# A change to a kernel

A Trainium2 kernel in raw Bass. Each change is traced through the code before it is run; then its result is given, and at the end why.

## The inputs

From the reference program:

~~~python
D_MODEL = 1024
BATCH = 1
SEQ = 512
DEPTH = 2
CHUNK = 64
N_EVEN = (DEPTH + 1) // 2
N_ODD = DEPTH // 2
EPS = 1e-6
LN_EPS = 1e-5
ROPE_THETA = 10000.0
CONV_DIM = D_MODEL
CONV_WIDTH = 31
RWKV_HEAD = 64
RWKV_HEADS = D_MODEL // RWKV_HEAD
RWKV_DIM = RWKV_HEADS * RWKV_HEAD
LORA_DIM = 64
GN_EPS = 64e-5
ATT_HEADS = 16
ATT_HEAD_DIM = 128
ATT_DIM = ATT_HEADS * ATT_HEAD_DIM
IDX_HEADS = 8
IDX_HEAD_DIM = 64
TOPK_MAX = 256
Q_BLOCK = 128
EVEN_SIZES = (CONV_DIM, CONV_DIM, CONV_DIM,
              RWKV_DIM, RWKV_DIM, RWKV_DIM,
              LORA_DIM, LORA_DIM, RWKV_DIM)
EVEN_COLS = sum(EVEN_SIZES)
EVEN_OUT = CONV_DIM + RWKV_DIM
ODD_SIZES = (ATT_DIM, ATT_HEAD_DIM, ATT_HEAD_DIM,
             IDX_HEADS * IDX_HEAD_DIM, IDX_HEAD_DIM, IDX_HEADS,
             ATT_DIM)
ODD_COLS = sum(ODD_SIZES)
N_MIXERS = 2
N_LRU_LAYERS = (DEPTH + 1) // 2
N_FOX_LAYERS = DEPTH // 2
LRU_WIDTH = 1536
LRU_BLOCKS = 12
LRU_BLOCK_W = LRU_WIDTH // LRU_BLOCKS
CONV_WIDTH_2 = 4
def setup_inputs(seed=0):
    out = dict(first_inputs(seed))
    for name, value in second_inputs(seed + 1).items():
        if name != "x":
            out[name + "_2"] = value
    return out
def setup_inputs(seed=0):
    import zlib
    import numpy as np
    out = dict(_drawn_inputs(seed))
    spreads = {}
    factors = {'rwkv_mu_lora': 3.111, 'rwkv_w_up': 4.76, 'lru_ba_2': 35.212, 'lru_bx_2': 8.0}
    for name, (base, spread) in spreads.items():
        noise = np.random.default_rng([zlib.crc32(name.encode()), seed]).standard_normal(out[name].shape)
        drawn = base * np.exp(spread * noise) if base else spread * noise
        out[name] = __import__('jax').numpy.asarray(drawn.astype(out[name].dtype))
    for name, factor in factors.items():
        out[name] = (out[name] * factor).astype(out[name].dtype)
    return out
~~~

## The kernel

This version passes the check below. Parts that the changes do not touch are left out, as marked.

~~~python
from collections import deque
from contextlib import ExitStack
import numpy as np
from concourse import mybir
ALU = mybir.AluOpType
ACT = mybir.ActivationFunctionType
F32 = mybir.dt.float32
F32R = mybir.dt.float32r
I32 = mybir.dt.int32
P = 128
T = 512
D = 1024
# ... lines 13 to 18 left out
CH = 64
# ... lines 20 to 127 left out
class Kernel:
# ... lines 129 to 213 left out
    def even_buffers(self, scope):
# ... lines 215 to 219 left out
        with ExitStack() as inner:
            sb = lambda name, shape: self.sb(name, shape, scope=inner)
# ... lines 222 to 225 left out
            self.K, self.B, self.V = ([sb(f"{n}{i}", [P, NCH, CH]) for i in range(2)] for n in "KBV")
            self.carry = [sb(f"carry{i}", [P, NCH]) for i in range(2)]
            self.mids = sb("mids", [P, NCH])
            self.MM = [sb(f"MM{h}", [P, TT, 3, CH]) for h in range(2)]
            self.NN = sb("N", [P, 2, TT, CH])
            self.PT = sb("PT", [P, 2, TT, CH])
            self.W = [sb(f"W{i}", [P, 2, TT, CH]) for i in range(4)]
            self.inner = sb("inner", [P, 2 * TT * KB])
            self.turned = {n: sb(f"{n}_t", [P, TT, P]) for n in "AVKB"}
            self.PA = sb("PA", [P, 2, TT, CH])
            self.Z = sb("Z", [P, TT, P])
            self.Gm = sb("G", [P, 2, TT, CH])
            self.S = sb("S", [P, 2, TT, CH])
            self.padded = [sb(f"padded{i}", [P, TAPS - 1 + T]) for i in range(2)]
        with ExitStack() as inner:
            self.even_out = self.out_buffers(2 * DT, inner)
            self.rotary_buffers(inner)
# ... lines 243 to 252 left out
    def odd_buffers(self, scope):
# ... lines 254 to 272 left out
        with ExitStack() as inner:
            self.odd_out = self.out_buffers(AH, inner)
    def lru_buffers(self, scope):
        self.Y = self.sb("lru_y", [P, LT, T], scope=scope)
        with ExitStack() as inner:
            sb = lambda name, shape: self.sb(name, shape, scope=inner)
            self.gates_w = sb("lru_gates_w", [P, 2, LRU])
            self.lru_padded = [sb(f"lru_padded{i}", [P, LTAPS - 1 + T]) for i in range(3)]
            self.lru_tmp = [{n: sb(f"lru_{n}{i}", [P, T]) for n in ("xc", "gate", "r", "i", "decay", "root")}
                            for i in range(2)]
            pairs, sq = self.out_buffers(LT, inner)
            self.lru_out = pairs[LT // 2:] + pairs[:LT // 2], sq
    def fox_buffers(self, scope):
        self.G = self.sb("fox_gate", [P, DT, T], scope=scope)
        with ExitStack() as inner:
            sb = lambda name, shape: self.sb(name, shape, scope=inner)
# ... lines 289 to 297 left out
        with ExitStack() as inner:
            self.fox_out = self.out_buffers(DT, inner)
# ... lines 300 to 581 left out
def start_tensor(k, e):
    need, did = k.links("tensor")
    key = ("even", 6 * DT)
    block = k.acc.take(("activated", "v_copy", "lora"))
# ... lines 586 to 796 left out
    def split(i):
        own_high(e, need, did, s, i, pairs, src, [*src_ready(i), *(free(i) if free else k.ended(stage))])
    def blocks():
        yield 0.0
        if begun:
            round_ahead(k, e, need, did, k.nth[(name, *out_order()[0])] + NSPLIT)
        for i in range(early, n - 1):
            split(i)
        for b, (cb, part) in enumerate(out_order()):
            if (cb, part) == (0, 1):
                yield 2.0
                split(n - 1)
            yield b + 0.99
            if (cb, part) == (DT - 1, 1):
                square_scalar(k, e, need, did, nxt, cb, [("made", "x", s, cb)], sq, both=bool(gain))
            round_ahead(k, e, need, did, k.nth[name, cb, part] + NSPLIT)
            if (cb, part) == (DT - 1, 0):
                for w in need(("multiplied", "spread", s)):
                    e.wait_ge(*w)
                e.activation(k.rms[:, 0, :], k.ones[:, 0:TT], ACT.Sqrt).then_inc(*did("activated", "sqrt_ready", s))
            if cb and part == (cb < DT - 1):
                square_scalar(k, e, need, did, nxt, cb - 1, [("made", "x", s, cb - 1), ("vecs_in",)], sq, both=bool(gain))
                if gain:
                    square_scalar(k, e, need, did, nxt, cb - 1, [], sq, 1, gain(cb - 1), True)
    merge(*last, *beside, blocks())
def out_vector(k, e, need, did, s, name, pairs, src, src_ready, sq, nxt, stage, x_ready, gate=None, gate_ready=None,
               last=(), beside=(), both=False, early=0, free=None):
    n = len(pairs)
    def split(i):
        own_low(e, need, did, s, i, pairs, src, free(i) if free else k.ended(stage))
    def squares(i):
        square_vector(k, e, need, did, nxt, i, sq, both=both)
        if both:
            square_vector(k, e, need, did, nxt, i, sq, 1, True)
    def blocks():
        yield 0.0
        for i in range(early, n - 1):
            if own_rest(s, i)[0] == "made":
                split(i)
        for b, (cb, part) in enumerate(out_order()):
            if (cb, part) == (0, 1):
                yield 2.0
                if own_rest(s, n - 1)[0] == "made":
                    split(n - 1)
            yield b + 0.99
            if (cb, part) == (DT - 1, 0):
                squares(cb - 1)
            if part == 0:
                continue
            xs = k.x[:, cb, :]
            for w in need(("projected", (name, cb, 1)), *x_ready(cb), gate_ready):
                e.wait_ge(*w)
            if gate is None:
                e.tensor_tensor(xs, k.bank.get((name, cb)), xs, ALU.add).then_inc(*did("made", "x", s, cb))
            else:
                e.scalar_tensor_tensor(xs, k.bank.get((name, cb)), gate(cb), xs, ALU.mult, ALU.add).then_inc(
                    *did("made", "x", s, cb))
            if 1 < cb < DT - 1:
                squares(cb - 1)
    merge(*last, *beside, blocks())
def out_gpsimd(k, e, need, did, s, name, pairs, src, src_ready, stage, last=(), early=0, free=None, begun=False):
    n = len(pairs)
    def split(i):
        own_low(e, need, did, s, i, pairs, src, free(i) if free else k.ended(stage))
    def blocks():
        yield 0.0
        if begun:
            rest_ahead(k, e, need, did, k.nth[(name, *out_order()[0])] + NSPLIT)
        for i in range(early, n - 1):
            if own_rest(s, i)[0] == "pooled":
                split(i)
        for b, (cb, part) in enumerate(out_order()):
            if (cb, part) == (0, 1):
                yield 2.0
                if own_rest(s, n - 1)[0] == "pooled":
                    split(n - 1)
            yield b + 0.99
            rest_ahead(k, e, need, did, k.nth[name, cb, part] + NSPLIT)
    merge(*last, blocks())
FIRST_ORDER = {
# ... lines 877 to 920 stand in the diff
        cg37 cg40 cg41 cg42 cg43 cg44 cg45 cg46 cg47 cg50 cg51 cg52 cg53 cg54 cg55 cg56 cg57 cg60 cg61 cg62 cg63 cg64
        cg65 cg66 cg67 cg70 cg71 cg72 cg73 cg74 cg75 cg76 cg77 out00 out01 out02 out03 out04 out05 out06 out07
        out10 out11 out12 out13 out14 out15 out16 out17""",
    "vector": """
        tV ada0 mm0 mm1 N N_t val_done' tap25' ada1 ada2 ada3 f_norm tap26' tap27' tB tap28' tap29' tap30' sq1
        f_out tap0 tap1 sq2 sq2p tap2 tap3 tap4 tap5 sq3p tap6 tap7 tap8 tap9 tap10 tap11 sq4 turn0 merge0 tap12 tap13
        tap14 tap15 tap16 turn1 cg_done0 tap17 tap18 tap19 merge1 PAt tap20 tap21 tap22 tap23 tap24 cg_done1 G C
        chain1 chain2 tap25 tap26 tap27 tap28 tap29 tap30 chain3 chain4 chain5 chain6 U centre0 centre1 centre2
        centre3 centre4 centre5 centre6 cg_done2 centre7 ln0 ln1 f_norm^ cg_done3 f_out^ ln2 ln_out0 ln3 ln_out1 cg_done4
# ... lines 930 to 936 stand in the diff
        yb_hi6 cg_done7 yb_hi7 wcg70 wcg71""",
    "gpsimd": """
        inner wgate0' wgate1' below wgate0 wgate1 wcg00 wcg01 wcg10 wcg11 wcg20 wcg21 wcg30 wcg31 wcg40
        wcg41 wcg50 wcg51 wcg60 wcg61 wcg70 wcg71"""}
def token(label):
    return label if isinstance(label, str) else "".join(token(part) if isinstance(part, (str, tuple)) else str(part)
                                                        for part in label)
class Times:
    def __init__(self, engine, p):
        self.p = p
        self.first, self.order, self.last = ({t: i / len(names) for i, t in enumerate(names)} for names in (
            table[engine].split() for table in (FIRST_ORDER, ORDER, LAST_ORDER)))
    def __getitem__(self, label):
        name = token(label)
        if self.p == DT:
            return DT - 1 + self.last[name + "^"]
        early = name + "^" * (self.p + 1)
        if early in self.first:
            return 2 * self.first[early] - 1
        for late in range(3):
            key = name + "'" * late
            at = self.p + late
            table = self.last if at >= DT - 1 else self.order
            if key in table:
                return min(at, DT - 1) + table[key]
        assert False, (self.p, label)
def block_times(at, name):
    return [at[name, i] for i in range(DT)]
def even_key(name, q):
    return ("even", {"k": 4 * DT, "r": 3 * DT, "v": 5 * DT, "glu": DT, "val": 0, "gate": 6 * DT + 1, "cg": 2 * DT}[name] + q)
def conv_gate_buffers(k):
    return [flat(k.AR[0][:, 0, :, :]), flat(k.AR[0][:, 1, :, :]), flat(k.K[0][:, :, :]), flat(k.B[0][:, :, :]), flat(k.V[0][:, :, :])]
def by_parity(w):
    return w[:, :, :, :].rearrange("p h (c s) t -> p (h c) s t", s=2)
def even_tensor(k, e):
    need, did = k.links("tensor")
    h = h_ready("even")
    def block(key, until, times):
        taken = k.acc.take(until)
        k.bank[key] = taken[0]
        return project(k, e, need, did, key, taken, k.H, h, times)
    def alone(name, lhsT, rhs, until, *ready):
        bank, free = k.work.take(until)
        k.bank[name] = bank
        for w in need(*free, *ready):
            e.wait_ge(*w)
        e.matmul(bank[:, :], lhsT, rhs, start=True, stop=True, skip_group_check=True).then_inc(*did("multiplied", *name))
    def products(q, at):
        cols = slice(q * P, (q + 1) * P)
        yield at["w_up"]
        alone(("w_up", q), k.lora_up[0:LORA, cols], k.squares[0:LORA, 0, :], ("activated", "decay", q),
              ("lora_up_in",), ("activated", "lora", 0))
        alone(("a_up", q), k.lora_up[LORA:P, cols], k.squares[LORA:P, 0, :], ("activated", "rate", q),
              ("activated", "lora", 1))
        yield at["kk_sum"]
        alone(("kk_sum", q), k.head_ones[:, :], k.tables[:, 2, :], ("activated", "kk_root", q), ("activated", "kk_sq", q))
        yield at["bonus_sum"]
        alone(("bonus_sum", q), k.head_ones[:, :], k.shifted["r"][:, 1:], ("made", "bonus", q), ("made", "rk", q))
    def blocks(q, at):
        yield from block(even_key("k", q), ("activated", "k_copy", q), block_times(at, "k"))
        yield from block(even_key("r", q), ("activated", "r_copy", q), block_times(at, "r"))
        yield from block(even_key("v", q), ("activated", "v_copy", q), block_times(at, "v"))
        yield from block(even_key("glu", q), ("activated", "glu", q), block_times(at, "glu"))
        yield from block(even_key("val", q), ("made", "val", q), block_times(at, "val"))
    def gate(p, at):
        yield from block(even_key("gate", p), ("activated", "gate", p), block_times(at, "gate"))
    def finish(p, at):
        yield at["f_sum2"]
        alone(("f_sum2", p), k.head_ones[:, :], k.post[1][:, :], ("activated", "f_root", p), ("activated", "f_square", p))
    def banks(name, p, n, *until):
        taken = [k.work.take(u) for u in (until * n if len(until) == 1 else until)]
        for i, (bank, _) in enumerate(taken):
            k.bank[name, p, i] = bank
        return [t[0] for t in taken], [f for t in taken for f in t[1]]
    def wait(*steps):
        for w in need(*steps):
            e.wait_ge(*w)
    def mul(out, lhsT, rhs, start=True, stop=True):
        return e.matmul(out, lhsT, rhs, start=start, stop=stop, skip_group_check=True)
    def at_chunk(c):
# ... lines 1017 to 1026 left out
    def turns(p, at):
        i, V_t = p % 2, k.turned["V"]
        two = lambda ap: ap.rearrange("p c t -> p (c t)")
        for name, until, src in (("A", "activated", lambda c: k.AR[i][:, 0, 2 * c:2 * c + 2, :]),
                                 ("V", "made", lambda c: k.V[i][:, 2 * c:2 * c + 2, :]),
# ... lines 1032 to 1035 left out
            wait(*free, *{"A": [("made", "A", p)], "V": [("activated", "V", p)], "K": [("made", "K", p)],
                          "B": [("made", "B", p)]}[name])
            for c in range(TT):
                if name == "V":
# ... lines 1040 to 1043 left out
            if name == "V":
                yield at["Z"]
                by_token("Z", p, ("activated", "Z", p), lambda c, h, gs: k.MM[h][gs, c, 0, :], V_t, ("made", "tV", p),
# ... lines 1047 to 1055 left out
    def solve(p, at):
        i, w = p % 2, k.W
        A_t, V_t, K_t, B_t = (k.turned[n] for n in "AVKB")
        U0, U, PAt = (by_rows(v) for v in w[1:])
        MM, PT, PA, G, S, AR, K, B = k.MM, k.PT, k.PA, k.Gm, k.S, k.AR[i], k.K[i], k.B[i]
        N, N_t, below, N2, N2_t, N4, N4_t, N8, inner = solve_buffers(k)
# ... lines 1062 to 1075 left out
        yield at["N"]
        taken = [k.work.take(("activated", "N", p, h)) for h in range(2)]
        for h, (bank, free) in enumerate(taken):
            k.bank["N", p, h] = bank
# ... lines 1080 to 1088 left out
        m.then_inc(*did("multiplied", "N", p))
        yield at["sq1"]
        quarters("sq1", p, N_t, N, [("activated", "sq1", p)], ("made", "N_t", p))
        yield at["sq2"]
        quarters("sq2", p, N2_t, N2, [("activated", "sq2", p)], ("activated", "sq1", p), ("made", "sq1", p))
        yield at["sq2p"]
        quarters("sq2p", p, N2, inner, [("made", "sq2p", p)], ("pooled", "inner", p))
        yield at["sq3"]
        quarters("sq3", p, N4_t, N4, [("activated", "sq3", p)], ("activated", "sq2", p), ("made", "sq2", p))
        yield at["sq3p"]
        quarters("sq3p", p, N4, inner, [("made", "sq3p", p)], ("made", "sq2p", p))
        yield at["sq4"]
        quarters("sq4p", p, N8, inner, [("made", "sq4p", p)], ("activated", "sq3", p), ("made", "sq3p", p))
        yield at["off0"]
        quarters("off0", p, below, inner, [("activated", "off0", p)], ("pooled", "below", p), ("made", "sq4p", p))
        yield at["merge0"]
        quarters("merge0", p, N_t, N, [("made", "merge0", p)], ("made", "turn0", p), ("activated", "off0", p))
        yield at["off1"]
        bank, free = k.work.take(("activated", "off1", p, 0), ("activated", "off1", p, 1))
        k.bank["off1", p, 0] = bank
        wait(*free, ("made", "merge0", p), ("activated", "N", p, 1))
        for n in range(2 * TT):
            h, c = divmod(n, TT)
            for g in range(2):
                m = mul(bank[QUARTERS[2 * g], n * KB:(n + 1) * KB], k.NN[QUARTERS[2 * g + 1], h, c, 0:KB],
                        inner[QUARTERS[2 * g + 1], n * KB:(n + 1) * KB])
        m.then_inc(*did("multiplied", "off1", p))
        yield at["merge1"]
        bank, free = k.work.take(("made", "merge1", p))
        k.bank["merge1", p, 0] = bank
        wait(*free, ("made", "turn1", p), ("activated", "off1", p, 0), ("activated", "off1", p, 1))
# ... lines 1120 to 1123 left out
        m.then_inc(*did("multiplied", "merge1", p))
        inverse = ("made", "merge1", p)
        wait(("activated", "upper", p))
        yield at["PAt"]
        by_token("PAt", p, ("made", "PAt", p), lambda c, h, gs: PT[gs, h, c, :], A_t, ("activated", "tA", p), inverse)
        yield at["U0"]
        by_token("U0", p, ("activated", "U0", p), lambda c, h, gs: PT[gs, h, c, :], k.Z, ("activated", "Z", p), inverse)
        yield at["PA"]
        bank, free = banks("PA", p, 2, ("activated", "PA", p, 0), ("activated", "PA", p, 1))
        wait(*free, ("activated", "tA", p), inverse)
        for c, g, gs, h, hs in by_head:
            m = mul(bank[g][hs, at_chunk(c)], A_t[gs, c, hs], PT[gs, h, c, :])
        m.then_inc(*did("multiplied", "PA", p))
        yield at["G"]
        bank, free = banks("G", p, 2, ("made", "G", p, 0), ("made", "G", p, 1))
        wait(*free, ("made", "PAt", p), ("made", "tB", p))
        for c, g, gs, h, hs in by_head:
            if 0 < 2 * c + g < NCH - 1:
                m = mul(bank[g][hs, at_chunk(c)], PAt[gs, c, hs], B_t[gs, c, hs])
        m.then_inc(*did("multiplied", "G", p))
        yield at["C"]
        bank, free = banks("C", p, 2, ("made", "C", p, 0), ("made", "C", p, 1))
        wait(*free, ("activated", "tK", p), ("made", "tV", p))
# ... lines 1147 to 1149 left out
        wait(("activated", "U0", p), ("made", "tB", p))
        for c, g, gs, h, hs in by_head:
            if 2 * c + g < NCH - 1:
                m = mul(bank[g][hs, at_chunk(c)], B_t[gs, c, hs], U0[gs, c, hs], False, True)
        m.then_inc(*did("multiplied", "C", p))
        for j in range(1, NCH - 1):
# ... lines 1156 to 1158 left out
            wait(*free, ("made", "G", p, 0), ("made", "G", p, 1), ("made", "C", p, 1) if j == 1 else ("made", "S", p, j - 1))
            for h, hs in HEADS:
                m = mul(bank[hs, at_chunk(j)], G[hs, j % 2, j // 2, :], state(j, hs))
# ... lines 1162 to 1164 left out
        wait(*free, ("activated", "PA", p, 1), ("made", "S", p, NCH - 2))
        for c, g, gs, h, hs in by_head:
            m = mul(bank[h][gs, at_chunk(c)], PA[hs, g, c, :], state(2 * c + g, hs))
        m.then_inc(*did("multiplied", "U", p))
        yield at["Y"]
        y, free = banks("y", p, 2, ("activated", "t1", p, 0), ("activated", "t1", p, 1))
# ... lines 1171 to 1219 left out
def solve_buffers(k):
    N, N_t, N2, N2_t, N4, N4_t, N8, below = (w[:, s, :, :].rearrange("p c t -> p (c t)") for w in k.W for s in range(2))
    return N, N_t, below, N2, N2_t, N4, N4_t, N8, k.inner[:, :]
# ... lines 1223 to 1226 left out
def even_vector(k, e):
    need, did = k.links("vector")
    t0, t1, t2, rate, diff = (k.tables[:, i, :] for i in range(5))
    sg, cum, ex, kk, sq, gl = t0, t1, t2, t1, t2, t0
# ... lines 1231 to 1237 left out
    def prepare(q, at):
        i = q % 2
        vv = lambda n: k.vec("rwkv_vec", n * DT + q)
        AR, K, B = k.AR[i], k.K[i], k.B[i]
        gone = [("multiplied", "solved", q - 2), ("made", "S", q - 2, NCH - 2)] if q > 1 else []
        yield at["cum"]
        ready(("activated", "decay", q))
        e.tensor_scalar(sg, sg, 0.5, 0.5, ALU.mult, ALU.add).then_inc(*did("made", "decay", q))
        ready(("made", "decay", q), ("pooled", "masks"), *([("made", "B", q - 1), ("activated", "kk_sq", q - 1)] if q else []))
# ... lines 1247 to 1249 left out
        yield at["powers"]
        ready(("made", "cum", q), *([("made", "kk_norm", q - 1), ("multiplied", "kk_sum", q - 1)] if q else []))
        e.tensor_tensor(e3, c3, mid.to_broadcast([P, NCH, CH]), ALU.subtract).then_inc(*did("made", "powers", q))
        yield at["carry"]
        ready(("activated", "up_to", q), ("activated", "mids", q), *gone)
        e.tensor_tensor(k.carry[i][:, 0:NCH - 1], AR[:, 1, 0:NCH - 1, CH - 1], k.mids[:, 1:], ALU.mult).then_inc(
            *did("made", "carry", q))
        kz, rz, vz = (k.shifted[n][:, 1:] for n in "krv")
        yield at["k_lerp"]
        lerp("k", q, k.vec("mu_rkv", DT + q))
        yield at["kk_norm"]
        ready(("activated", "kk_root", q), ("made", "k_lerp", q), ("activated", "mids", q), ("made", "powers", q))
        e.scalar_tensor_tensor(kk, kz, vv(2), sq, ALU.mult, ALU.mult).then_inc(*did("made", "kk_norm", q))
        yield at["A"]
        ready(("made", "kk_norm", q), ("activated", "before", q))
        e.scalar_tensor_tensor(AR[:, 0, :, :], chunks(kk), -1.0, AR[:, 0, :, :], ALU.mult, ALU.mult).then_inc(
            *did("made", "A", q))
        ready(("activated", "rate", q), ("made", "A", q))
        e.scalar_tensor_tensor(kk, rate, 1.0, kk, ALU.add, ALU.mult).then_inc(*did("made", "kk_rate", q))
# ... lines 1269 to 1272 left out
        e.tensor_scalar(rate, rate, k.half_k_a[:, q:q + 1], k.keep[:, q:q + 1], ALU.mult, ALU.add).then_inc(*did("made", "k_rate", q))
        ready(("made", "k_rate", q))
        e.tensor_tensor(kz, kz, rate, ALU.mult).then_inc(*did("made", "k", q))
# ... lines 1276 to 1280 left out
        ready(("made", "r_lerp", q), ("activated", "up_to", q), ("made", "carry", q))
# ... lines 1282 to 1287 left out
        yield at["V"]
# ... lines 1289 to 1310 left out
    def finish(p, at):
        a, b = k.post[0][:, :], k.post[1][:, :]
        yield at["f_norm"]
        ready(("activated", "f_root", p), ("activated", "f_square", p))
        e.scalar_tensor_tensor(a, a, k.vec("rwkv_vec", 4 * DT + p), b, ALU.mult, ALU.mult).then_inc(*did("made", "f_norm", p))
        yield at["f_out"]
# ... lines 1317 to 1330 left out
    def solve(p, at):
        w, PT, MM, PA, G, S = k.W, k.PT, k.MM, k.PA, k.Gm, k.S
        N, N_t, below, N2, N2_t, N4, N4_t, N8, inner = solve_buffers(k)
# ... lines 1334 to 1343 left out
        yield at["N"]
        for h in range(2):
            ready(("multiplied", "N", p), ("pooled", "masks"))
            e.tensor_tensor(squares_of(N)[:, h * TT:(h + 1) * TT, :], chunks(got("N", p, h)[:, 0:TT * CH])[:, :, KB:],
                            k.within16[:, :].unsqueeze(1).to_broadcast([P, TT, KB]), ALU.mult).then_inc(*did("made", "N", p, h))
# ... lines 1349 to 1352 left out
        def add(label, *steps):
            yield at[label[:3] if label == "sq4p" else label]
            ready(("multiplied", label, p), *steps)
            e.tensor_tensor(inner, got(label, p)[:, 0:2 * TT * KB], inner, ALU.add).then_inc(*did("made", label, p))
        yield from turn(N_t, N, "N_t", ("made", "N", p, 0), ("made", "N", p, 1))
        yield from turn(N2_t, N2, "sq1", ("activated", "sq1", p))
        yield from turn(N4_t, N4, "sq2", ("activated", "sq2", p))
        yield from add("sq2p", ("pooled", "inner", p))
        yield from add("sq3p", ("made", "sq2p", p))
        yield from add("sq4p", ("made", "sq3p", p))
        yield from turn(N_t, inner, "turn0", ("made", "sq4p", p))
        yield from add("merge0", ("made", "sq4p", p))
        yield from turn(N2_t, inner, "turn1", ("made", "merge0", p))
        yield at["merge1"]
        ready(("multiplied", "merge1", p))
        e.tensor_copy(PT[:, :, :, KB:].rearrange("p h c t -> p (h c) t"), squares_of(got("merge1", p)[:, 0:2 * TT * KB])).then_inc(
            *did("made", "merge1", p))
        U0, U, PAt = (by_rows(v) for v in w[1:])
        yield at["PAt"]
        ready(("multiplied", "PAt", p))
        e.tensor_copy(PAt, tiles(got("PAt", p))).then_inc(*did("made", "PAt", p))
        yield at["G"]
        for g in range(2):
            a, b = (1, TT) if g == 0 else (0, TT - 1)
            ready(("multiplied", "G", p))
            e.tensor_tensor(G[:, g, a:b, :], chunks(got("G", p, g)[:, a * CH:b * CH]), every(k.ident64, b - a), ALU.add).then_inc(
                *did("made", "G", p, g))
        yield at["C"]
        carry = k.carry[i]
        for g in range(2):
            n = TT - g
            ready(("multiplied", "C", p), ("made", "carry", p))
            e.tensor_tensor(S[:, g, 0:n, :], chunks(got("C", p, g)[:, 0:n * CH]),
                            carry[:, g:NCH - 1:2].unsqueeze(2).to_broadcast([P, n, CH]), ALU.mult).then_inc(
                *did("made", "C", p, g))
        for j in range(1, NCH - 1):
            yield at["chain", j]
            s = S[:, j % 2, j // 2, :]
            ready(("multiplied", "chain", p, j), ("made", "C", p, 1))
            e.scalar_tensor_tensor(s, got("chain", p)[:, j * CH:(j + 1) * CH], carry[:, j:j + 1], s, ALU.mult, ALU.add).then_inc(
                *did("made", "S", p, j))
        yield at["U"]
        for h, hs in HEADS:
            ready(("multiplied", "U", p), ("activated", "U0", p))
            e.tensor_tensor(U[:, :, hs], chunks(got("U", p, h)[:, 0:TT * CH]), U0[:, :, hs], ALU.add).then_inc(
# ... lines 1398 to 1454 left out
def even_scalar(k, e):
    need, did = k.links("scalar")
    t0, t1, t2, rate, diff = (k.tables[:, i, :] for i in range(5))
    sg, cum, ex, kk, sq, gl = t0, t1, t2, t1, t2, t0
# ... lines 1459 to 1466 left out
    def inverse_root(buf, q):
        e.activation(buf, k.bank.get(("kk_sum", q)), ACT.Relu, bias=k.minus_least).then_inc(*did("activated", "kk_over", q))
# ... lines 1469 to 1471 left out
        e.activation(buf, buf, ACT.Exp, scale=-0.5).then_inc(*did("activated", "kk_root", q))
    def prepare(q, at):
        i = q % 2
        AR, K, V = k.AR[i], k.K[i], k.V[i]
        gone = [("multiplied", "solved", q - 2), ("made", "S", q - 2, NCH - 2)] if q > 1 else []
        e3 = chunks(ex)
        yield at["decay"]
        ready(("multiplied", "w_up", q), ("made", "half_bias", 0), *([("pooled", "prior", q - 1), ("made", "val", q - 1)] if q else []))
        e.activation(sg, k.bank.get(("w_up", q)), ACT.Tanh, bias=k.half_bias[:, q:q + 1], scale=0.5).then_inc(
            *did("activated", "decay", q))
        yield at["powers"]
        ready(("made", "cum", q), ("made", "carry", q - 1) if q else None)
        e.activation(k.mids[:, :], chunks(cum)[:, :, CH // 2 - 1], ACT.Exp, scale=-DECAY).then_inc(*did("activated", "mids", q))
        ready(("made", "powers", q), *gone)
        e.activation(AR[:, 1, :, :], e3, ACT.Exp, scale=-DECAY).then_inc(*did("activated", "up_to", q))
        e.activation(K[:, :, :], e3, ACT.Exp, scale=DECAY).then_inc(*did("activated", "over", q))
        yield at["before"]
        ready(("pooled", "prior", q))
        e.activation(AR[:, 0, :, :], e3, ACT.Exp, scale=-DECAY).then_inc(*did("activated", "before", q))
        yield at["rate"]
        ready(("multiplied", "a_up", q), ("made", "k", q - 1) if q else None)
        e.activation(rate, k.bank.get(("a_up", q)), ACT.Tanh, bias=k.half_bias[:, DT + q:DT + q + 1], scale=0.5).then_inc(
            *did("activated", "rate", q))
        yield at["k_copy"]
        copy("k", q, even_key("k", q), ("made", "rk", q - 1) if q else ("pooled", "shifted"))
        yield at["kk_sq"]
        ready(("made", "k_lerp", q), ("activated", "before", q))
        e.activation(sq, k.shifted["k"][:, 1:], ACT.Square, scale=k.vec("rwkv_vec", 2 * DT + q)).then_inc(
            *did("activated", "kk_sq", q))
        yield at["kk_root"]
        ready(("multiplied", "kk_sum", q))
        inverse_root(sq, q)
        yield at["r_copy"]
        copy("r", q, even_key("r", q), ("multiplied", "bonus_sum", q - 1) if q else ("pooled", "shifted"))
        yield at["v_copy"]
        copy("v", q, even_key("v", q), *([("activated", "V", q - 1), ("made", "bonus", q - 1)] if q else
                                         [("activated", "lora", 0), ("activated", "lora", 1)]))
        yield at["V"]
        ready(("made", "v_lerp", q), ("multiplied", "solved", q - 2) if q > 1 else None)
        e.activation(flat(V[:, :, :]), k.shifted["v"][:, 1:], ACT.Copy).then_inc(*did("activated", "V", q))
    def glu(q, at):
        yield at["glu_done"]
        ready(("projected", even_key("glu", q)), ("pooled", "prior", q))
        e.activation(gl, k.bank.get(even_key("glu", q)), ACT.Tanh, scale=0.5).then_inc(*did("activated", "glu", q))
    def gate(p, at):
        yield at["gate_done"]
        ready(("projected", even_key("gate", p)), ("made", "yb", p - 1) if p else None)
        e.activation(k.rwkv_gate, k.bank.get(even_key("gate", p)), ACT.Silu).then_inc(*did("activated", "gate", p))
    def finish(p, at):
        b = k.post[1][:, :]
        yield at["f_square"]
        ready(("activated", "t1", p, 1), ("made", "f_norm", p - 1) if p else None)
        e.activation(b, k.post[0][:, :], ACT.Square).then_inc(*did("activated", "f_square", p))
        yield at["f_log"]
        ready(("multiplied", "f_sum2", p), ("pooled", "constants"))
        e.activation(b, k.bank.get(("f_sum2", p)), ACT.Ln, bias=k.gn_eps, scale=1.0 / RH).then_inc(
            *did("activated", "f_log", p))
        yield at["f_root"]
        ready(("activated", "f_log", p))
        e.activation(b, b, ACT.Exp, scale=-0.5).then_inc(*did("activated", "f_root", p))
# ... lines 1532 to 1536 left out
    def turns(p, at):
        old = ("multiplied", "solved", p - 1) if p else None
        yield at["tA"]
        copy_tiles(k.turned["A"][:, :, :], "tA", p, old)
        yield at["Z"]
        copy_tiles(k.Z[:, :, :], "Z", p, old)
        yield at["tK"]
        copy_tiles(k.turned["K"][:, :, :], "tK", p, old)
    def solve(p, at):
        w, PA = k.W, k.PA
        old = ("multiplied", "solved", p - 1) if p else None
        N, N_t, below, N2, N2_t, N4, N4_t, N8, inner = solve_buffers(k)
# ... lines 1549 to 1551 left out
        yield at["N"]
        for h in range(2):
            ready(("made", "N", p, h), ("pooled", "below", p - 1) if p else None)
            e.activation(k.NN[:, h, :, :], chunks(got("N", p, h)[:, 0:TT * CH]), ACT.Copy).then_inc(*did("activated", "N", p, h))
        yield at["sq1"]
        copy(N2, "sq1")
        yield at["sq2"]
        copy(N4, "sq2")
        yield at["sq3"]
        copy(N8, "sq3")
        yield at["off0"]
        copy(N, "off0")
        yield at["off1"]
        for g in range(2):
            qs = QUARTERS[2 * g]
            ready(("multiplied", "off1", p))
            e.activation(N2[qs, :], got("off1", p)[qs, 0:2 * TT * KB], ACT.Copy).then_inc(*did("activated", "off1", p, g))
        ready(("made", "merge0", p))
        e.activation(k.PT[:, :, :, 0:KB].rearrange("p h c t -> p (h c) t"), squares_of(inner), ACT.Copy, scale=k.upper[:, :]).then_inc(
            *did("activated", "upper", p))
        yield at["U0"]
        copy_tiles(by_rows(w[1]), "U0", p)
        yield at["PA"]
        for g in range(2):
            ready(("multiplied", "PA", p))
            e.activation(PA[:, g, :, :], chunks(got("PA", p, g)[:, 0:TT * CH]), ACT.Copy).then_inc(*did("activated", "PA", p, g))
        yield at["t1"]
        t1 = k.post[0][:, :].rearrange("p (c g t) -> p c g t", g=2, t=CH)
        for g in range(2):
            ready(("multiplied", "solved", p), ("made", "yb", p - 1) if p else None)
            e.activation(t1[:, :, g, :], chunks(got("y", p, g)[:, 0:TT * CH]), ACT.Copy).then_inc(*did("activated", "t1", p, g))
# ... lines 1583 to 1643 left out
def even_gpsimd(k, e):
# ... lines 1645 to 1655 left out
    def prepare(q, at):
        yield at["prior"]
        ready(("activated", "over", q), ("activated", "up_to", q), ("made", "decay", q))
        e.tensor_tensor(ex, ex, sg, ALU.subtract).then_inc(*did("pooled", "prior", q))
        yield at["k_diff"]
        lerp("k", q, ("made", "v_lerp", q - 1 if q else "lora"))
        yield at["r_diff"]
        lerp("r", q, ("made", "k_lerp", q))
        yield at["v_diff"]
        lerp("v", q, ("made", "r_lerp", q))
    def solve(p, at):
        N, N_t, below, N2, N2_t, N4, N4_t, N8, inner = solve_buffers(k)
        every_square = lambda mask: mask[:, :].unsqueeze(1).to_broadcast([P, 2 * TT, KB])
        yield at["inner"]
        ready(("made", "N_t", p))
        e.tensor_tensor(squares_of(inner), squares_of(N_t), every_square(k.ident32), ALU.add).then_inc(*did("pooled", "inner", p))
        yield at["below"]
        ready(("activated", "N", p, 0), ("activated", "N", p, 1))
        e.tensor_tensor(squares_of(below), k.NN[:, :, :, KB:].rearrange("p h c t -> p (h c) t"), every_square(k.below16),
                        ALU.mult).then_inc(*did("pooled", "below", p))
# ... lines 1676 to 1967 left out
def odd_vector(k, e):
# ... lines 1969 to 1992 left out
    def scores():
        at = score_times()
        for i in range(SCORES):
            t, head, before = score_item(i)
            if i % 2 == 0:
                yield at["score", i // 2]
            ready(("activated", "score", i), ("made", "wi"), ("made", "admitted", t) if before is None else ("made", "score", before))
# ... lines 2000 to 2233 left out
def recurrence_labels():
    return [("gates", 0), ("gates", 1), "decay", "tanh", "input", "root", "scan"]
# ... lines 2236 to 2239 left out
def lru_rates_vector(k, e, need, did):
    rate, aux = k.lru_rate, k.lru_aux
# ... lines 2242 to 2244 left out
    e.tensor_copy(rate[:, 0, :], k.vec("lru_a", 0, LT)).then_inc(*did("made", "lru_a"))
    yield 5.0
    softplus_of_minus(e, need, did, "lru_softplus", rate[:, 0, :], aux[:, 0, :], aux[:, 1, :], aux[:, 2, :], [])
    for w in need(("made", "lru_softplus", "done")):
        e.wait_ge(*w)
    e.tensor_scalar(rate[:, 1, :], rate[:, 0, :], LRU_C / 2, None, ALU.mult).then_inc(*did("made", "lru_rate", 1))
    for w in need(("made", "lru_rate", 1)):
        e.wait_ge(*w)
    e.tensor_scalar(rate[:, 0, :], rate[:, 0, :], -LRU_C / 2, None, ALU.mult).then_inc(*did("made", "lru_rate", 0))
# ... lines 2254 to 2291 left out
def lru_vector(k, e):
# ... lines 2293 to 2324 left out
    def recurrence(n):
        at = recurrence_times(n)
        xc, sg, r, i, decay, root = (k.lru_tmp[n % 2][b][:, :] for b in ("xc", "gate", "r", "i", "decay", "root"))
# ... lines 2328 to 2337 left out
        e.tensor_tensor_scan(r, decay, root, 0.0, ALU.mult, ALU.add).then_inc(*did("made", "lru_scan", n))
# ... lines 2339 to 2351 left out
def lru_scalar(k, e):
# ... lines 2353 to 2371 left out
    def recurrence(n):
        at = recurrence_times(n)
        r, i, decay, root = (k.lru_tmp[n % 2][b][:, :] for b in ("r", "i", "decay", "root"))
# ... lines 2375 to 2380 left out
        yield at["decay"]
        ready(("made", "lru_rate", 0), ("activated", "lru_gates", n, 0))
        e.activation(decay, r, ACT.Exp, scale=k.lru_rate[:, 0, n:n + 1], bias=k.lru_rate[:, 0, n:n + 1]).then_inc(
# ... lines 2384 to 2401 left out
def lru_gpsimd(k, e):
# ... lines 2403 to 2417 left out
    def recurrence(n):
        at = recurrence_times(n)
        decay, root = k.lru_tmp[n % 2]["decay"][:, :], k.lru_tmp[n % 2]["root"][:, :]
        yield at["tanh"]
        ready(("activated", "lru_decay", n), ("made", "lru_scan", n - 2) if n > 1 else None)
        e.tensor_tensor(root, decay, decay, ALU.mult).then_inc(*did("pooled", "lru_square", n))
# ... lines 2424 to 2443 left out
def fox_y_source(k):
    return lambda i: k.G[:, i, :]
# ... lines 2446 to 2516 left out
def fox_vector(k, e):
# ... lines 2518 to 2533 left out
    def gates():
        for p in range(DT):
            yield fox_end("fox_g", p)
            G = k.G[:, p, :]
            ready(("activated", "fox_g", p))
            e.scalar_tensor_tensor(G, G, 1.0, k.bank.get(("fox_g", p)), ALU.add, ALU.mult).then_inc(*did("made", "fox_g", p))
# ... lines 2540 to 2572 left out
    def finish(p):
        ready(("multiplied", "fox_o", p), ("made", "fox_g", p))
        e.scalar_tensor_tensor(k.G[:, p, :], k.bank.get(("fox_o", p)), 0.5, k.G[:, p, :], ALU.mult, ALU.mult).then_inc(
# ... lines 2576 to 2583 left out
    out_vector(k, e, need, did, "fox", "fox_out", k.fox_out[0], lambda i: k.G[:, i, :], lambda i: [("made", "fox_y", i)],
# ... lines 2585 to 2591 left out
def fox_scalar(k, e):
# ... lines 2593 to 2609 left out
    def projections(first, last):
        for name, p in fox_blocks()[first:last]:
            yield fox_end(name, p)
            ready(("projected", (name, p)))
            if name == "fox_g":
                e.activation(k.G[:, p, :], k.bank.get((name, p)), ACT.Tanh, scale=0.5).then_inc(*did("activated", name, p))
# ... lines 2616 to 2640 left out
    out_scalar(k, e, need, did, "fox", "fox_out", k.fox_out[0], lambda i: k.G[:, i, :], lambda i: [("made", "fox_y", i)],
               k.fox_out[1], "final", "fox", early=DT // 2, free=attention_left("fox", ("fox_o", DT - 1)), begun=True)
    norm_scalar(k, e, need, did, "final", None)
def fox_gpsimd(k, e):
# ... lines 2645 to 2677 left out
    out_gpsimd(k, e, need, did, "fox", "fox_out", k.fox_out[0], lambda i: k.G[:, i, :], lambda i: [("made", "fox_y", i)], "fox", early=DT // 2,
# ... lines 2679 to 2849 left out
~~~

## The check

Each version is built for the chip and then run in the instruction-level simulator with its race detector on. The run must end, and the outputs must be finite and agree with the reference within bounds. A version can fail by a data race, a semaphore race, a deadlock, NaN or inf, wrong values, a read of memory that it has not written, or a refusal by the build. The simulator fills memory that was never written with NaN and refuses most reads of bytes that still belong to an earlier tile.

## Change 1, to the kernel above

~~~diff
--- before.py
+++ after.py
@@ -877,44 +877,44 @@
     "tensor": """
         k0 k1 k2 k3 k4 w_up k5 k6 k7 r0 r1 r2 r3 r4 r5 r6 r7 v0 v1 kk_sum v2 v3 v4 v5 v6 v7 glu0 glu1 glu2 glu3 glu4
         glu5 glu6 glu7 val0 val1 val2 val3 val4 val5 val6 val7 tA^ mm0^ bonus_sum tV^ k0^ w_up^ k1^ k2^ k3^ k4^ k5^
-        mm1^ N^ k6^ k7^ Z^ sq1^ tK^ tB^ sq2^ sq2p^ sq3^ sq3p^ r0^ r1^ sq4^ r2^ r3^ r4^ off0^ r5^ r6^ merge0^
-        kk_sum^ r7^ off1^ v0^ v1^ v2^ v3^ merge1^ v4^ v5^ v6^ v7^ PAt^ U0^ PA^ G^ C^ glu0^ glu1^ chain1^ glu2^
+        mm1^ N^ k6^ k7^ Z^ sq1^ tK^ tB^ r0^ sq2^ sq2p^ r1^ r2^ sq3^ sq3p^ r3^ r4^ sq4^ r5^ off0^ r6^ merge0^
+        kk_sum^ r7^ off1^ v0^ v1^ v2^ merge1^ v3^ v4^ v5^ v6^ v7^ PAt^ U0^ PA^ G^ C^ glu0^ glu1^ chain1^ glu2^
         chain2^ glu3^ chain3^ glu4^ glu5^ glu6^ glu7^ chain4^ val0^ val1^ chain5^ val2^ val3^ val4^ val5^ val6^
         chain6^ val7^ U^ Y^ y^""",
     "vector": """
         cum powers carry k_lerp kk_norm A B r_lerp R rk v_lerp V mm0^ val_done tV^ tap0^ cum^ powers^ mm1^ N^ N_t^
-        carry^ tap1^ tap2^ sq1^ tap3^ tB^ tap4^ sq2^ sq2p^ k_lerp^ sq3p^ tap5^ sq4^ ada0^ tap6^ turn0^ tap7^ tap8^
-        merge0^ tap9^ ada1^ turn1^ tap10^ tap11^ tap12^ tap13^ tap14^ tap15^ merge1^ tap16^ PAt^ tap17^ G^ tap18^ C^
+        carry^ tap1^ tap2^ sq1^ tap3^ tB^ tap4^ sq2^ tap5^ sq2p^ k_lerp^ tap6^ sq3p^ tap7^ sq4^ turn0^ tap8^ tap9^
+        merge0^ turn1^ ada0^ tap10^ tap11^ tap12^ merge1^ tap13^ ada1^ tap14^ tap15^ tap16^ PAt^ tap17^ G^ tap18^ C^
         tap19^ chain1^ chain2^ ada2^ chain3^ kk_norm^ tap20^ ada3^ chain4^ A^ chain5^ B^ r_lerp^ chain6^ R^ U^ rk^
         v_lerp^ tap21^ tap22^ tap23^ tap24^ V^""",
     "scalar": """
         decay wk0 powers before rate k_copy kk_sq wk1 wr0 kk_root r_copy v_copy wr1 wv0 wv1 wglu0 V glu_done wglu1 tA^
-        wval0 wval1 decay^ powers^ before^ rate^ N^ sq1^ Z^ wk0^ k_copy^ wk1^ sq2^ tK^ sq3^ off0^ kk_sq^ off1^ kk_root^
+        wval0 wval1 decay^ powers^ before^ rate^ N^ sq1^ Z^ k_copy^ sq2^ wk0^ tK^ sq3^ wk1^ off0^ kk_sq^ off1^ kk_root^
         r_copy^ wr0^ wr1^ wv0^ v_copy^ U0^ PA^ wv1^ wglu0^ V^ glu_done^ t1^ wglu1^""",
     "gpsimd": """
-        prior wk0 k_diff wk1 wr0 wr1 wv0 wv1 wglu0 r_diff v_diff wglu1 wval0 wval1 prior^ inner^ k_diff^ wk0^
-        below^ wk1^ r_diff^ wr0^ wr1^ wv0^ wv1^ v_diff^ wglu0^ wglu1^ wval0^ wval1^"""}
+        prior wk0 k_diff wk1 wr0 wr1 wv0 wv1 wglu0 r_diff v_diff wglu1 wval0 wval1 prior^ inner^ k_diff^ below^
+        wk0^ wk1^ r_diff^ wr0^ wr1^ wv0^ wv1^ v_diff^ wglu0^ wglu1^ wval0^ wval1^"""}
 ORDER = {
     "tensor": """
         tA mm0 bonus_sum' tV k0 w_up gate0' k1 k2 k3 gate1' gate2' gate3' f_sum2 k4 k5 gate4' mm1 N gate5' gate6' k6
-        gate7' k7 Z sq1 tK tB sq2 sq2p sq3 sq3p r0 r1 sq4 r2 r3 r4 off0 r5 r6 merge0 kk_sum r7 off1 v0 v1
-        v2 v3 merge1 v4 v5 v6 v7 PAt U0 PA G C glu0 glu1 chain1 glu2 chain2 glu3 chain3 glu4 glu5 glu6 glu7 chain4
+        gate7' k7 Z sq1 tK tB r0 sq2 sq2p r1 r2 sq3 sq3p r3 r4 sq4 r5 off0 r6 merge0 kk_sum r7 off1 v0 v1
+        v2 merge1 v3 v4 v5 v6 v7 PAt U0 PA G C glu0 glu1 chain1 glu2 chain2 glu3 chain3 glu4 glu5 glu6 glu7 chain4
         val0 val1 chain5 val2 val3 val4 val5 val6 chain6 val7 U Y y""",
     "vector": """
         mm0 val_done' tV tap0 tap25' cum tap26' tap27' powers tap28' tap29' f_norm mm1 N tap30' N_t carry tap1 tap2
-        sq1 tap3 tB tap4 sq2 sq2p k_lerp sq3p f_out tap5 sq4 ada0 tap6 turn0 tap7 tap8 merge0 tap9 ada1 turn1 tap10
-        tap11 tap12 tap13 tap14 tap15 merge1 tap16 PAt tap17 G tap18 C tap19 chain1 chain2 ada2 chain3 kk_norm tap20
+        sq1 tap3 tB tap4 sq2 tap5 sq2p k_lerp tap6 sq3p f_out tap7 sq4 turn0 tap8 tap9 merge0 turn1 ada0 tap10 tap11
+        tap12 merge1 tap13 ada1 tap14 tap15 tap16 PAt tap17 G tap18 C tap19 chain1 chain2 ada2 chain3 kk_norm tap20
         ada3 chain4 A chain5 B r_lerp chain6 R U rk v_lerp tap21 tap22 tap23 tap24 V""",
     "scalar": """
-        tA wval0' wval1' decay f_square f_log f_root powers wgate0' wgate1' before rate gate_done' N sq1 Z wk0 k_copy wk1 sq2
-        tK sq3 off0 kk_sq off1 kk_root r_copy wr0 wr1 wv0 v_copy U0 PA wv1 wglu0 V glu_done t1 wglu1""",
+        tA wval0' wval1' decay f_square f_log f_root powers wgate0' wgate1' before rate gate_done' N sq1 Z k_copy sq2 wk0
+        tK sq3 wk1 off0 kk_sq off1 kk_root r_copy wr0 wr1 wv0 v_copy U0 PA wv1 wglu0 V glu_done t1 wglu1""",
     "gpsimd": """
-        prior wgate0' inner wgate1' k_diff wk0 below wk1 r_diff wr0 wr1 wv0 wv1 v_diff wglu0 wglu1 wval0
+        prior wgate0' inner wgate1' k_diff below wk0 wk1 r_diff wr0 wr1 wv0 wv1 v_diff wglu0 wglu1 wval0
         wval1"""}
 LAST_ORDER = {
     "tensor": """
         tA tV f_sum2 bonus_sum' gate0' mm0 mm1 N gate1' gate2' mean0 mean1 gate3' sq1 Z tK tB gate4' gate5' gate6'
-        gate7' gate0 gate1 gate2 gate3 gate4 gate5 gate6 gate7 cg00 sq2 sq2p sq3 sq3p mean2 mean3 mean4 mean5 mean6
+        gate7' gate0 gate1 gate2 gate3 sq2 sq2p gate4 gate5 sq3 sq3p gate6 gate7 cg00 mean2 mean3 mean4 mean5 mean6
         sq4 cg01 cg02 cg03 cg04 cg05 off0 merge0 off1 cg06 cg07 cg10 cg11 cg12 cg13 cg14 cg15 cg16 cg17
         merge1 cg20 cg21 PAt U0 PA G C cg22 cg23 cg24 cg25 chain1 chain2 cg26 cg27 cg30 cg31 cg32 cg33 cg34 chain3
         mean7 chain4 chain5 chain6 U Y y centre0 centre1 centre2 centre3 centre4 centre5 centre6 centre7 f_sum2^ cg35 cg36
@@ -930,7 +930,7 @@
         ln4 ln_out2 ln5 ln_out3 ln6 ln_out4 cg_done5 ln7 ln_out5 cg_done6 ln_out6 yb_lo0 yb_lo1 yb_lo2 yb_lo3 yb_lo4
         yb_lo5 yb_lo6 yb_lo7 cg_done7 ln_out7""",
     "scalar": """
-        tA f_square f_log f_root wval0' wval1' N sq1 wgate0' Z tK wgate1' gate_done' gate_done sq2 sq3 off0 wgate0 wgate1
+        tA f_square f_log f_root wval0' wval1' N sq1 wgate0' Z tK wgate1' gate_done' sq2 sq3 gate_done off0 wgate0 wgate1
         wcg00 off1 cg_done0 wcg01 wcg10 wcg11 U0 PA cg_done1 cg_done2 centre0 centre1 t1 f_square^ centre2 centre3 centre4
         centre5 wcg20 wcg21 centre6 centre7 ln_log f_log^ ln_root f_root^ wcg30 wcg31 cg_done3 ln0 ln1 cg_done4 wcg40 wcg41
         ln2 ln3 ln4 cg_done5 wcg50 wcg51 ln5 ln6 ln7 cg_done6 wcg60 wcg61 yb_hi0 yb_hi1 yb_hi2 yb_hi3 yb_hi4 yb_hi5
~~~

### Trace

1. The diff only reorders labels in the schedule strings; no instruction, operand, wait or shape is edited.
 - FIRST tensor: `r0^` moves before `sq2^`, `r1^ r2^` before `sq3^`, `r3^ r4^` before `sq4^`; `merge1^` moves up to before `v3^`. Touches acc banks, work banks and split weights.
 - FIRST vector: `tap5^` before `sq2p^`, `tap6^ tap7^` around `sq3p^`, `turn1^` earlier, `ada0^ ada1^` later, `merge1^` after `tap12^`.
 - FIRST scalar: `k_copy^ sq2^ wk0^ tK^ sq3^ wk1^ off0^` replaces `wk0^ k_copy^ wk1^ sq2^ tK^ sq3^ off0^`.
 - FIRST gpsimd: `below^` before `wk0^`.
 - ORDER, four engines: the same moves.
 - LAST tensor: `gate4`..`gate7` and `cg00` move behind `sq2 sq2p` and `sq3 sq3p`. LAST scalar: `gate_done` moves behind `sq3`.

2. Are all labels still present once? For `p` other than `DT`, `Times.__getitem__` asserts on a name that is in none of the tables it tries, and a duplicate would change an index. FIRST vector, reordered part: tap5, sq2p, k_lerp, tap6, sq3p, tap7, sq4, turn0, tap8, tap9, merge0, turn1, ada0, tap10-12, merge1, tap13, ada1, tap14-16. That is the old set. Tensor r0-r7 and v0-v7 each appear once, and scalar and gpsimd keep wk0, wk1 and below. The order inside each generator is also kept: taps ascend; sq2, sq2p, sq3p, sq4, turn0, merge0, turn1, merge1 stay in that sequence; wk0 precedes wk1 precedes wr0. Closed.

3. Do bank rotations change? `k.work.take` is called for the transposes, the sq steps, off, merge and kk_sum. Their mutual order on tensor is `tK tB sq2 sq2p sq3 sq3p sq4 off0 merge0 kk_sum off1 merge1 PAt` before and after. The blocks k, r, v, glu, val, gate use `k.acc.take`, and that order is also unchanged (gate, then cg00 in LAST). So each bank meets the same predecessor; only the position of the wait moves.

4. Can `r0`, now before `sq2`, wait on something behind scalar `sq2`? Its acc bank may be one whose release is `("activated", "k_copy", q)`. Scalar now has `Z k_copy sq2`. `k_copy` needs k's projection (k7, on tensor before Z) and `("made", "rk", q - 1)` from the preceding round. Chain: k7, k_copy, r0, tensor sq2, scalar sq2. No cycle. If the release is gate's, `gate_done'` stands before `N` on scalar. If it is val's, `val_done` stands early on vector.

5. Can `r0` wait on a weight half made by scalar `wk0`, which now sits behind scalar `sq2`? That would be a cycle: r0 on wk0, wk0 behind scalar sq2, scalar sq2 on tensor sq2, tensor sq2 behind r0. The printed idiom is `round_ahead(..., k.nth[name, cb, part] + NSPLIT)`: the rounding named after a block makes the block NSPLIT places later. NSPLIT is left out, but the old LAST order bounds it. Blocks run gate', gate, cg0, cg1. With NSPLIT 1, cg00 would need `wgate0`, which on scalar stood behind `off0`, while tensor `off0` stood behind cg00: a deadlock in a version that passes. So NSPLIT is at least 2.

6. With 2, FIRST: the halves before r0^ are val0, val1, k0^, k1^, so r0^ needs `wval0`, issued before `decay^`, and r4^ needs `wval1`. v0^ needs `wk0^`; scalar `wk0^` precedes `tK^`, and tensor v0^ is behind off1^. No cycle.
 In ORDER the halves gate0', gate1' lie near k. All rounding streams list `wgate0' wgate1'` ahead of `wk0 wk1`, so if the list follows nth, r0 needs `wgate0'`, ahead of `N` on scalar and ahead of `inner` on gpsimd. r4 needs `wgate1'`, v0 needs `wk0`. These close. If nth put k before gate', r0 would need wk0 and step 5's cycle would be real; the lines setting nth are left out. The issue order of the rounding labels points to gate' first. The residual risk stays open at that line.

7. gpsimd: `below` waits on `("activated", "N", p, 0)` and `("activated", "N", p, 1)`; scalar `N` is ahead of k_copy. `k_diff` ahead of it needs k_copy and the previous `v_lerp`. Tensor `off0` waits on `("pooled", "below", p)`, now issued earlier than before. wk0 behind it needs k's half, long projected. Closed.

8. Vector: `k_lerp` sits before `sq3p`. It needs `k_diff`, thus k_copy, which scalar issues before `sq2`; nothing in that chain waits on vector `sq3p`. Scalar `kk_sq`, after `off0`, needs `k_lerp`; tensor `kk_sum` is after merge0. Scalar off0 needs tensor off0, which needs `("made", "sq4p", p)`: vector sq4 is behind tap7 and f_out, neither moved ahead of an unmade producer. For `merge1` before v3: it waits on `turn1` (vector, now directly after merge0) and both `off1` copies; scalar off1 needs tensor off1 and `("made", "merge0", p)`. None needs v3. Closed.

9. Buffer reuse under the new order. `turn0` rewrites `N_t` (w[0] second half), read by tensor sq1 and by gpsimd `inner`. The tensor sq2p wait on `("pooled", "inner", p)` precedes sq4p, whose addition turn0 follows. `turn1` rewrites `N2_t`, read by tensor sq2, earlier in the chain to merge0. `below` lies in w[3], previously `PAt`; tensor G of p-1 precedes multiplied N of p, which leads to activated N. `k_copy` rewrites shifted k behind `("made", "rk", q - 1)`. Every edge is a stated wait chain, not a by-product of a moved label.

10. What do `ada0 ada1` lose by moving later? Their bodies are left out. They keep their order, and the labels they passed are taps, turns and merges. No printed line of those waits on ada. Nothing further can be shown.

11. LAST: tensor has `gate3 sq2 sq2p gate4 gate5 sq3 sq3p gate6 gate7 cg00`; scalar has `sq2 sq3 gate_done off0`. Leaving gate_done in its old place would have been a cycle only if sq2 or sq3 were needed before gate7: scalar gate_done needs gate7, behind tensor sq3, which needs `("activated", "sq2", p)`. The diff moves gate_done behind both copies, so it closes. Its other wait, `("made", "yb", p - 1)`, should come from the finish step near `f_out`, which vector lists before sq2. cg00's bank needs at worst gate_done, which waits only on gate7, already issued; tensor sq4 follows and needs scalar sq3, earlier than gate_done. gpsimd `wgate0' wgate1'` need gate7', before sq2.

12. Weighing: no race arises, since the ordering is by explicit named waits and the bank sequences are unchanged. The riskiest new placement is r0 ahead of sq2. Its bank closes by step 4, and its weight by the rounding distance of at least four halves with gate' ahead of k. The paired moves of k_copy and gate_done match the new tensor order. The forecast is a pass; a deadlock over split weights is the one remaining alternative.

Verdict before the run: it passes the check (chance of passing: 85 in 100).

### Result

The version passed the check. It also gave the right result on a Trainium2 chip.

## Why change 1 passed

A near version deadlocked:

~~~text
DeadlockException: Deadlock detected!
simulate(): machine quiescent with 6 timeline(s) still parked — deadlock:
  Core 0: ACT waits for PE, PE waits for ACT.
  Core 0: ACT is stuck at I-17445 (EventSemaphore, just before kernel.py:1519): projected (Sem101) is 97 and must be >= 98. PE I-6195 (Matmult, kernel.py:427) would add 1, but comes 70 instructions after I-6124, where PE is stuck; 360 more instructions would add to it.
[cut]
~~~

From that version to this one:

~~~diff
--- before.py
+++ after.py
@@ -931,5 +931,5 @@
         yb_lo5 yb_lo6 yb_lo7 cg_done7 ln_out7""",
     "scalar": """
-        tA f_square f_log f_root wval0' wval1' N sq1 wgate0' Z tK wgate1' gate_done' gate_done sq2 sq3 off0 wgate0 wgate1
+        tA f_square f_log f_root wval0' wval1' N sq1 wgate0' Z tK wgate1' gate_done' sq2 sq3 gate_done off0 wgate0 wgate1
         wcg00 off1 cg_done0 wcg01 wcg10 wcg11 U0 PA cg_done1 cg_done2 centre0 centre1 t1 f_square^ centre2 centre3 centre4
         centre5 wcg20 wcg21 centre6 centre7 ln_log f_log^ ln_root f_root^ wcg30 wcg31 cg_done3 ln0 ln1 cg_done4 wcg40 wcg41
~~~

The easiest place to break is the `LAST_ORDER` tensor stream. It now reads `gate3 sq2 sq2p gate4 gate5 sq3 sq3p gate6 gate7 cg00`, so `gate7` stands behind `sq3`. Tensor `sq3` is built with `quarters("sq3", p, N4_t, N4, [...], ("activated", "sq2", p), ...)`, so it needs the scalar copy `sq2`. Scalar `gate_done` does `ready(("projected", even_key("gate", p)), ...)`, so it needs the whole gate block, `gate7` included. The changed scalar line `gate_done' sq2 sq3 gate_done off0` lets the copy run before the engine stops on the projection.

The near version differs in that line alone: `gate_done` stood before `sq2`. ACT then stopped at `gate_done`, wanting `projected` at 98 and seeing 97. The matmul that would add the 1, I-6195, comes 70 instructions after I-6124, where PE was stuck. The message does not name PE's wait; it is likely `("activated", "sq2", p)` at `sq3`, which ACT would satisfy only after `gate_done`.

In the kernel before the change `gate_done` also preceded `sq2`, but tensor issued `gate0` to `gate7` ahead of `sq2`, which protected it.

The rule comes from the code and the message: each engine issues its own stream in order, so a wait must not stand ahead of work that its own producer needs.

The trace in hindsight. Step 11 decided it: it named the exact cycle that the near version then met.

False: step 1, "`gate4`..`gate7` and `cg00` move behind `sq2 sq2p` and `sq3 sq3p`". `gate4` and `gate5` go behind `sq2 sq2p` only and still precede `sq3`; step 11 prints the right order. Step 11's "which waits only on gate7" is also too narrow: `gate_done` waits on `("made", "yb", p - 1)` as well, as the same step says earlier.

Steps 5 and 6 rest on the left-out `NSPLIT` and `nth` and on a guessed rounding idiom; the bank release of `cg00` and the claim about gpsimd's `wgate0' wgate1'` in step 11, and `ada` in step 10, rest on left-out lines too. The pass settles that `r0` ahead of `sq2` closes no cycle over `wk0`, but not the value of `NSPLIT`.

To carry over. When a change to per-engine order strings moves projection blocks behind solve steps on the tensor engine, check each scalar label that waits on the moved block: it must not stand ahead of a copy that the tensor engine needs before finishing that block.
